# A change to a kernel

A Trainium2 kernel in raw Bass. Each change is traced through the code before it is run; then its result is given, and at the end why.

## The inputs

From the reference program:

~~~python
D_MODEL = 1024
BATCH = 1
SEQ = 1024
DEPTH = 1
DEC_BATCH = 8
DEC_SEQ = 16
PAST_LEN = 512
CHUNK = 64
MIX_W = D_MODEL // 2
N_BRANCH = 4
CONV_W = 4
EPS = 1e-6
S5_GROUP = 16
S5_GROUPS = MIX_W // S5_GROUP
S5_STATE = 64
GDN_HEADS = 4
GDN_DK = MIX_W // GDN_HEADS
GDN_DV = MIX_W // GDN_HEADS
LRU_BLOCKS = 8
LRU_BW = MIX_W // LRU_BLOCKS
LRU_C = 8.0
SSD_HEADS = 8
SSD_HEADDIM = MIX_W // SSD_HEADS
SSD_GROUPS = 2
SSD_STATE = 128
SSD_CONV_DIM = MIX_W + 2 * SSD_GROUPS * SSD_STATE
N_EXPERTS = 16
N_EXPERT_GROUPS = 4
EXPERTS_PER_GROUP = N_EXPERTS // N_EXPERT_GROUPS
TOP_K = 2
D_EXPERT = D_MODEL // 2
MOE_BLOCK = 128
IN_SPLITS = (MIX_W, 3 * MIX_W, MIX_W, GDN_HEADS, GDN_HEADS, MIX_W, MIX_W, MIX_W, SSD_CONV_DIM, SSD_HEADS, N_BRANCH * D_MODEL)
IN_COLS = sum(IN_SPLITS)
kernel_name = 'hybrid_streaming_encoder_step'
~~~

The reference program's inputs, by name, type and shape:

~~~text
x_prompt: float32 [1, 1024, 1024]
x_sample: float32 [8, 16, 1024]
c_prompt: float32 [1, 1024]
c_sample: float32 [8, 1024]
state_s5_re: float32 [1, 8, 32, 64]
state_s5_im: float32 [1, 8, 32, 64]
state_gdn: float32 [1, 8, 4, 128, 128]
cache_gdn_conv: float32 [1, 8, 3, 1536]
state_lru: float32 [1, 8, 512]
cache_lru_conv: float32 [1, 8, 3, 512]
state_ssd: float32 [1, 8, 8, 64, 128]
cache_ssd_conv: float32 [1, 8, 3, 1024]
norm_mix_w: float32 [1, 1024]
norm_moe_w: float32 [1, 1024]
norm_final_w: float32 [1024]
w_ada: float32 [1, 1024, 6144]
b_ada: float32 [1, 6144]
w_in: float32 [1, 1024, 9232]
s5_a_re: float32 [1, 32, 64]
s5_a_im: float32 [1, 32, 64]
s5_b_re: float32 [1, 32, 64, 16]
s5_b_im: float32 [1, 32, 64, 16]
s5_c_re: float32 [1, 32, 16, 64]
s5_c_im: float32 [1, 32, 16, 64]
s5_log_dt: float32 [1, 32]
s5_d: float32 [1, 512]
s5_w_glu: float32 [1, 512, 512]
gdn_conv_w: float32 [1, 4, 1536]
gdn_a_log: float32 [1, 4]
gdn_dt_bias: float32 [1, 4]
gdn_norm_w: float32 [1, 128]
lru_conv_w: float32 [1, 4, 512]
lru_conv_b: float32 [1, 512]
lru_w_a: float32 [1, 8, 64, 64]
lru_b_a: float32 [1, 512]
lru_w_x: float32 [1, 8, 64, 64]
lru_b_x: float32 [1, 512]
lru_lambda: float32 [1, 512]
ssd_conv_w: float32 [1, 4, 1024]
ssd_conv_b: float32 [1, 1024]
ssd_a_log: float32 [1, 8]
ssd_dt_bias: float32 [1, 8]
ssd_d: float32 [1, 8]
ssd_norm_w: float32 [1, 512]
w_branch: float32 [1, 4, 512, 1024]
w_out: float32 [1, 1024, 1024]
router_w: float32 [1024, 16]
router_bias: float32 [16]
moe_w_gate: float32 [1, 16, 1024, 512]
moe_w_up: float32 [1, 16, 1024, 512]
moe_w_down: float32 [1, 16, 512, 1024]
~~~

## The kernel

This version passes the check below. Parts that the changes do not touch are left out, as marked.

~~~python
from contextlib import ExitStack
import numpy as np
import concourse.bass as bass
from concourse import mybir
F32 = mybir.dt.float32
ALU = mybir.AluOpType
ACT = mybir.ActivationFunctionType
AX = mybir.AxisListType
P = 128
D = 1024
KD = D // P
NP_TOK, NSEQ, SLEN = 1024, 8, 16
T = NP_TOK + NSEQ * SLEN
N3 = T // 3
NT = T // P
MIX = D // 2
KM = MIX // P
GH, SH = 4, 8
NE = 16
BLK = 128
NB = -(-(2 * T + NE * (BLK - 1)) // BLK)
EPS = 1e-6
Q5 = 8
NQ = T // Q5
# ... lines 25 to 28 left out
ROUND = 12582912.0
# ... lines 30 to 45 left out
def plan_tiles():
# ... lines 47 to 61 left out
    names += [x for m in range(4) for x in (("lru_r", m, 0), ("lru_i", m, 1))]
    names += merge(2)
# ... lines 64 to 71 stand in the diff
        at[(name, m)] = (s, count[s])
        count[s] += 1
    return at
FILL = plan_tiles()
def plan_loads():
# ... lines 77 to 88 left out
    add(("ua", 0), ("s5_bc", 0), ("glu", 0))
    merge(0)
# ... lines 91 to 96 stand in the diff
def slot_count(a, g):
    n = 0
# ... lines 99 to 111 left out
def build(nc, A):
    with ExitStack() as ctx:
        def sb(name, shape):
            return ctx.enter_context(nc.sbuf_tensor(name, shape, F32))
        def sem(name):
            return ctx.enter_context(nc.semaphore(name))
# ... lines 118 to 123 left out
        hist = sb("hist", [P, 24 * 24])
# ... lines 125 to 133 left out
        ARENA = 46080
        arena = sb("arena", [P, ARENA])
        psum = ctx.enter_context(nc.psum_tensor("psum", [P, 8 * 512], F32))
        def cut(start, n):
            assert start + n <= ARENA
            return arena[:, start:start + n]
        W = [cut(0, 4096), cut(4096, 4096)]
        AW = [cut(at, 4096) for at in (0, 4096, 8192, 12288, 17408, 31232)]
        HT = cut(8192, KD * T).rearrange("p (k t) -> p k t", k=KD)
        Y = cut(17408, KM * T).rearrange("p (k t) -> p k t", k=KM)
        R0 = 22016
        MRG0 = 36864
        merged = cut(MRG0, KD * T).rearrange("p (k t) -> p k t", k=KD)
        X = cut(R0, KD * T).rearrange("p (k t) -> p k t", k=KD)
        def bank(b, n=512, w=1):
            return psum[:, 512 * b:512 * b + n]
        def pset(s):
            return psum[:, 1536 * s:1536 * (s + 1)].rearrange("p (b c) -> p b c", b=3)[:, :, 0:N3]
        def tri3(ap):
            return ap.rearrange("p (b c) -> p b c", b=3)
        def c_(name, a=0, n=None):
            o, w = CST[name]
            return cst[:, o + a:o + a + (w if n is None else n)]
        def v_(name, a=0, n=1):
            return vec[:, VEC[name][0] + a:VEC[name][0] + a + n]
        ident, ones = c_("ident"), c_("ones")
        mod3 = mod[:, :].rearrange("p (m s) -> p m s", s=9)
# ... lines 161 to 167 stand in the diff
        s_dve = sem("s_dve"); s_act = sem("s_act")
        s_phase = sem("s_phase")
        s_aw = [sem("s_aw%d" % i) for i in range(6)]
        s_cond = sem("s_cond"); s_ada = sem("s_ada"); s_mod = sem("s_mod")
        s_sq = sem("s_sq"); s_sq_used = sem("s_sq_used"); s_root = sem("s_root"); s_h = sem("s_h"); s_recip = sem("s_recip")
        s_cb = sem("s_cb"); s_conv = sem("s_conv")
        r_z = sem("r_z"); r_l = sem("r_l"); r_sg = sem("r_sg")
        s_sig = sem("s_sig"); s_acc = sem("s_acc")
        s_out = sem("s_out"); s_pstate = sem("s_pstate")
        c_bc = sem("c_bc"); c_cols = sem("c_cols"); c_diff = sem("c_diff"); c_exp = sem("c_exp")
        c_gram = sem("c_gram"); c_tok = sem("c_tok"); c_ops = sem("c_ops"); c_lk = sem("c_lk"); c_p = sem("c_p")
        c_ps = sem("c_ps"); c_d = sem("c_d"); c_x = sem("c_x"); c_w = sem("c_w"); c_nw = sem("c_nw"); c_u = sem("c_u")
        c_us = sem("c_us"); c_o = sem("c_o"); c_os = sem("c_os"); c_ut = sem("c_ut"); c_um = sem("c_um")
        c_s = sem("c_s"); c_ss = sem("c_ss")
        d_bc = sem("d_bc"); d_diff = sem("d_diff"); d_exp = sem("d_exp"); d_ops = sem("d_ops"); d_y = sem("d_y")
        d_ys = sem("d_ys"); d_bm = sem("d_bm"); d_s = sem("d_s"); d_ss = sem("d_ss"); d_gated = sem("d_gated")
        l_sp = sem("l_sp"); l_col = sem("l_col"); l_a = sem("l_a"); l_m = sem("l_m"); l_b = sem("l_b"); l_done = sem("l_done")
        a_mag = sem("a_mag"); a_th = sem("a_th"); a_sin = sem("a_sin"); a_u = sem("a_u"); a_wb = sem("a_wb")
        a_wt = sem("a_wt"); a_wc = sem("a_wc"); a_uc = sem("a_uc"); a_v = sem("a_v"); a_ve = sem("a_ve")
# ... lines 187 to 195 stand in the diff
        e_st = [sem("e_st%d" % i) for i in range(2)]
        f_y = [sem("f_y%d" % i) for i in range(2)]; f_f = sem("f_f"); f_t = sem("f_t"); f_x = sem("f_x")
        class Steps:
            def __init__(self, eng, own):
# ... lines 200 to 203 left out
            def then(self, ins, s=None):
                s = self.own if s is None else s
                self.tell(ins, s)
                self.eng.wait_ge(s, self.n[s.name])
        def end_phase(eng, n):
            eng.drain().then_inc(s_phase, 1)
            eng.wait_ge(s_phase, 3 * (n + 1))
        def wait_fill(eng, name, m):
            s, k = FILL[(name, m)]
            eng.wait_ge(s_fill[s], k + 1)
            return s
        def freed(eng, name, m):
            s, k = FILL[(name, m)]
            eng.wait_ge(s_free[s], k + 1)
        def wait_load(eng, a, g):
            s = SLOT[(a, g)]
            eng.wait_ge(s_w[s], 16 * slot_count(a, g))
            return W[s]
        block = ctx.enter_context(nc.Block())
# ... lines 223 to 263 left out
        assert Rs + CAW + T + 1024 + NQ + 2 * P <= MRG0
        sB4 = rows[:, 0:1024].rearrange("p (w q r c) -> p w q r c", w=2, q=4, c=32)
        sLAST = [small[:, 256 + 36 * w:292 + 36 * w].rearrange("p (q b) -> p q b", b=9) for w in range(4)]
        st = [cut(Rl + i * T, T) for i in range(4)]
# ... lines 268 to 274 stand in the diff
        btab = cut(G0 + 144 * 8, NB * NB)
        cmpA, cmpB = cut(31232, 576), cut(31232 + 576, 576)
        ones_row, mask_row, cum_row = cut(E0, T), cut(E0 + 2 * T, T), cut(E0 + 3 * T, T)
        htok = [cut(17408, D), cut(18432, D)]
        INT = mybir.dt.int32
        w12 = hist[:, 0:18].rearrange("p (k c) -> p k c", k=2)
        posf, posi = hist[:, 20:38], hist[:, 40:58].bitcast(INT)
        idxi = hist[:, 60:60 + NB].bitcast(INT)
        ecol = hist[0:16, 100:110]
# ... lines 284 to 290 stand in the diff
        xT = [cut(14336, D), cut(15360, D)]
        esg, ehid, ehT = cut(16384, 512), cut(16896, 512), cut(17408, 512)
        yb = [cut(17920, D), cut(18944, D)]
        yg = [[cut(12288 + 1024 * (2 * i + k), D) for k in range(2)] for i in range(2)]
        ff = [cut(16384, D), cut(17408, D)]
# ... lines 296 to 302 stand in the diff
        colK, colW, colL = small[:, 116:124], small[:, 124:132], small[:, 132:196]
        nexpa = small[0:16, 200:201]
        S5N = ["dt", "mag", "th", "sin", "cos", "den", "fre", "fim", "t0", "t1", "lre", "lim", "c1", "s1"]
# ... lines 306 to 310 left out
        def over(ap, n):
            return ap.unsqueeze(2).to_broadcast([ap.shape[0], ap.shape[1], n])
        def by(ap, n):
            return ap.unsqueeze(1).to_broadcast([ap.shape[0], n, ap.shape[1]])
        sq_no, sq_reader, root_no = {}, {}, {}
# ... lines 316 to 322 stand in the diff
                if i < terms - 1:
# ... lines 324 to 329 left out
        def pe_tile(pe, name, m, w, src, K):
            s, k = FILL[(name, m)]
            if k >= 1:
                pe.wait_ge(s_free[s], k)
# ... lines 334 to 338 left out
        def pe_group(pe, name, g, src, K, per):
            w = wait_load(pe, name, g).rearrange("p (m k c) -> p m k c", m=4096 // (K * P), k=K)
            for m in range(per):
                pe_tile(pe, name, per * g + m, w[:, m], src, K)
        def pe_sumsq(pe, name, m, sq):
            s, k = FILL[(name, m)]
            if k >= 1:
                pe.wait_ge(s_free[s], k)
            terms = sq_no[(name, m)]
            for i, q in enumerate(terms):
                pe.wait_ge(s_sq, q + 1)
                for n in range(3):
                    last = nc.tensor.matmul(pset(s)[:, n, :], ones, sq[q % 2][:, n * N3:(n + 1) * N3],
                                            start=(i == 0), stop=(i == len(terms) - 1))
                last.then_inc(s_sq_used if i < len(terms) - 1 else s_fill[s], 1)
        def act_sumsq(act, name, m, sq, srcs):
            for q, src in zip(sq_no[(name, m)], srcs):
                if q >= 2:
                    act.wait_ge(*sq_reader[q - 2])
                nc.scalar.activation(sq[q % 2], src, ACT.Square).then_inc(s_sq, 1)
        def act_root(St, name, m, dst, scale):
            s = wait_fill(St.eng, name, m)
            if root_no[(name, m)] >= 1:
                St.eng.wait_ge(s_recip, root_no[(name, m)])
            nc.scalar.activation(tri3(dst), pset(s), ACT.Sqrt, bias=c_("eps"), scale=scale).then_inc(s_free[s], 1)
        def dve_recip(V, name, m, rs, rt):
            freed(V.eng, name, m)
            V.then(nc.vector.reciprocal(rs, rt), s_recip)
        def dve_norm(V, x, h, aw, sh):
            for k in range(KD):
                V.then(nc.vector.tensor_tensor(h[:, k, :], x[:, k, :], V.rs, ALU.mult))
                nc.vector.tensor_scalar(h[:, k, 0:NP_TOK], h[:, k, 0:NP_TOK], aw[:, k, 0:1], sh[:, k, 0:1],
                                        ALU.mult, ALU.add)
                hs = seqs(h[:, k, :])
                V.then(nc.vector.tensor_tensor(hs, hs, over(aw[:, k, 1:9], SLEN), ALU.mult))
                V.then(nc.vector.tensor_tensor(hs, hs, over(sh[:, k, 1:9], SLEN), ALU.add),
                       s_h if k == KD - 1 else None)
        def cb_seq(c):
            return c[:, 3 + NP_TOK:CW].rearrange("p (b t) -> p b t", t=3 + SLEN)
        def act_conv_in(St, name, m, n, c):
# ... lines 379 to 381 left out
            ps, d = pset(s), c[n % 2]
# ... lines 383 to 393 left out
        def dve_conv(V, n, c, dst, wname, wt, ntile, bias=None):
# ... lines 395 to 413 left out
        MERGES = [1, 3, 2, 0]
# ... lines 415 to 423 left out
        def act_merge(act, k):
            at = MERGES.index(k) * KD
            for m in range(KD):
                s = wait_fill(act, "gate%d" % k, m)
                if at + m >= 2:
                    act.wait_ge(s_acc, at + m - 1)
                nc.scalar.activation(tri3(mg_sig[m % 2]), pset(s), ACT.Sigmoid).then_inc(s_free[s], 1)
        def dve_merge(V, k):
            for m in range(KD):
                freed(V.eng, "gate%d" % k, m)
                s = wait_fill(V.eng, "br%d" % k, m)
                dst = merged[:, m, :] if k == MERGES[0] else mg_tmp
                nc.vector.tensor_tensor(tri3(dst), tri3(mg_sig[m % 2]), pset(s), ALU.mult).then_inc(s_free[s], 1)
                freed(V.eng, "br%d" % k, m)
                if k == MERGES[0]:
                    V.eng.sem_inc(s_acc, 1)
# ... lines 440 to 459 stand in the diff
        def store_block(sp, j):
            sp.wait_ge(e_ya, j + 1)
            sp.wait_ge(e_yd, j + 1)
            sp.dma_start(y_rows[j * BLK:(j + 1) * BLK, :], yb[j % 2]).then_inc(e_st[j % 2], 16)
        @block.sync
        def _(sp):
            for dst, name in ((cst, "cst"), (vec, "vec"), (cond, "cT"), (hist, "hist"), (wrows, "wrows"), (wrouter, "wrouter")):
                sp.dma_start(dst[:, :], A[name]).then_inc(s_const, 16)
            for g, a in enumerate(ADA_SLOT):
                if g == ADA_EARLY:
                    sp.dma_start(X, A["xT"]).then_inc(s_x, 16)
                if a in ADA_SLOT[:g]:
                    sp.wait_ge(s_ada, g - ADA_SLOT[:g][::-1].index(a))
                sp.dma_start(AW[a], A["ada"][g]).then_inc(s_aw[a], 16)
            before = {a: ("ada", g) for g, a in enumerate(ADA_SLOT) if a < 2}
            for a, g, s in LOADS:
                if s in before:
# ... lines 477 to 479 left out
                    elif pa == "gdn_state":
                        sp.wait_ge(c_ss, NC7)
                        sp.dma_start(A["gdn_p"], cS).then_inc(s_pstate, 16)
                        sp.wait_ge(c_ss, NC7 + GH)
                        sp.dma_start(A["gdn_s"], W[s]).then_inc(s_pstate, 16)
                        sp.wait_ge(s_pstate, 32)
                    elif pa == "ssd_state":
                        sp.wait_ge(d_ss, NC7)
                        sp.dma_start(A["ssd_p"], dH).then_inc(s_pstate, 16)
                        sp.wait_ge(d_ss, NC7 + NSEQ)
                        sp.dma_start(A["ssd_s"], W[s]).then_inc(s_pstate, 16)
                        sp.wait_ge(s_pstate, 64)
                    elif pa == "lru_w":
                        sp.wait_ge(s_phase, 3 * 10)
                    elif pa == "s5_bc":
                        sp.wait_ge(s_phase, 3 * 12)
# ... lines 496 to 498 left out
                sp.dma_start(W[s], A[a][g]).then_inc(s_w[s], 16)
# ... lines 500 to 516 stand in the diff
                other = sp.value_load(eint[:, 3, j:j + 1], min_val=0, max_val=WSET)
                if j:
                    sp.wait_ge(e_d, j)
                sp.dma_start(arena[:, bass.ds(other, 12288)], A["moe"][bass.ds(nxt, 1)].rearrange("a p c -> (a p) c"),
                             cond=(new > 0)).then_inc(e_w[j % 2], 16)
                if j:
# ... lines 523 to 529 stand in the diff
            sp.wait_ge(s_out, 16 * 4)
        @block.tensor
        def _(pe):
            pe.wait_ge(s_const, 16 * 6)
# ... lines 534 to 544 left out
            pe.wait_ge(s_h, 1)
            s, k = FILL[("rows", 0)]
            pe.wait_ge(s_free[s], k) if k else None
            wr = wrows[:, :].rearrange("p (k c) -> p k c", k=KD)
# ... lines 549 to 562 left out
            for c in range(NT):
                t0 = c * P
                sample = c == NC7
                ck = lambda m: QKV[:, m, t0:t0 + P]
                hs = [slice(h * P, (h + 1) * P) for h in range(GH)]
# ... lines 568 to 664 left out
            for c in range(NT):
                t0 = c * P
# ... lines 667 to 730 left out
            for i in range(4):
# ... lines 732 to 739 left out
                for w in range(2):
                    for q in range(4):
                        dst = bank(2 + 2 * w + q // 2)[:, NQ * (q % 2):NQ * (q % 2 + 1)]
# ... lines 743 to 750 left out
                for q in range(4):
                    dst = psum[:, 256 * q:256 * (q + 1)]
# ... lines 753 to 759 left out
                for q in range(4):
# ... lines 761 to 763 left out
                    for h in range(2):
                        dst = bank(6 + j % 2)[:, NQ * h:NQ * (h + 1)]
# ... lines 766 to 774 left out
            for m in range(4):
                pe_tile(pe, "glu", m, wg[:, m], U, KM)
# ... lines 777 to 803 stand in the diff
            pe.wait_ge(m_pos, 1)
            for c in range(NT):
# ... lines 806 to 814 stand in the diff
                    pe.wait_ge(e_xc, j)
                for k in range(KD):
                    last = nc.tensor.transpose(bank(2 + k // 4)[:, P * (k % 4):P * (k % 4 + 1)],
                                               xg[j % 2][:, k * P:(k + 1) * P], ident)
                last.then_inc(e_xt, 1)
            turn_block(0)
            for j in range(NB):
# ... lines 822 to 845 left out
                for n in range(2):
                    for k in range(4):
                        last = nc.tensor.matmul(bank(6 + n), ehT[:, k * P:(k + 1) * P],
# ... lines 849 to 855 stand in the diff
                    pe.wait_ge(f_x, c - 1)
                for k in range(KD):
# ... lines 858 to 866 stand in the diff
            act.wait_ge(s_const, 16 * 6)
            S.then(nc.scalar.activation(cond[:, :], cond[:, :], ACT.Silu), s_cond)
            act.wait_ge(s_x, 16)
# ... lines 870 to 889 left out
            for c in range(NT):
# ... lines 891 to 896 left out
                for n in range(2 * LEV0[c], 2 * (LEV0[c] + LEV[c])):
                    f = n % 2
                    act.wait_ge(c_p, n + 1)
                    nc.scalar.activation(cPS[:, 256 * f:256 * (f + 1)], bank(7 * f)[:, 0:256], ACT.Copy).then_inc(c_ps, 1)
                act.wait_ge(c_u, c + (2 if sample else 1))
                nc.scalar.activation(cU, bank(7 if sample else 4), ACT.Copy).then_inc(c_us, 1)
# ... lines 903 to 988 left out
            for i in range(4):
# ... lines 990 to 992 left out
                nc.scalar.activation(wb[:, 1024:2048], psum[:, 2048:3072], ACT.Copy).then_inc(a_wc, 1)
# ... lines 994 to 996 left out
                for w, x0 in ((0, "s5_x0r"), (1, "s5_x0i")):
                    v = sV[w].rearrange("p (b q n) -> p b q n", b=2, q=2)
                    ps = psum[:, 1024 * (w + 1):1024 * (w + 2)].rearrange("p (b c) -> p b c", b=2)[:, :, 0:2 * NQ]
                    ps = ps.rearrange("p b (q n) -> p b q n", q=2)
# ... lines 1001 to 1026 left out
            for m in range(4):
                s = wait_fill(act, "glu", m)
                nc.scalar.activation(tri3(st[m]), pset(s), ACT.Sigmoid).then_inc(s_free[s], 1)
# ... lines 1030 to 1048 stand in the diff
                    act.wait_ge(e_u, j - 1)
                nc.scalar.activation(xT[j % 2], psum[:, 1024:2048], ACT.Copy).then_inc(e_xc, 1)
            act_turned(0)
            for j in range(NB):
# ... lines 1053 to 1059 left out
                if j >= 2:
                    act.wait_ge(e_st[j % 2], 16 * (j // 2))
# ... lines 1062 to 1089 stand in the diff
                for k in range(2):
                    pool.indirect_dma_start(out=yg[c % 2][k], out_offset=None, in_=y_rows,
                                            in_offset=bass.IndirectOffsetOnAxis(
                                                ap=posi[:, NT * k + c:NT * k + c + 1], axis=0)).then_inc(f_y[c % 2], 16)
        @block.vector
        def _(dve):
            V = Steps(dve, s_dve)
            tt, ts, stt = nc.vector.tensor_tensor, nc.vector.tensor_scalar, nc.vector.scalar_tensor_tensor
            dve.wait_ge(s_const, 16 * 6)
# ... lines 1099 to 1105 left out
            dve.wait_ge(s_x, 16)
# ... lines 1107 to 1113 left out
            ts(tri3(rowt[0][0:16]), pset(s)[0:16], v_("dtb")[0:16], None, ALU.add).then_inc(s_free[s], 1)
            freed(dve, "rows", 0)
            dve.sem_inc(r_z, 1)
# ... lines 1117 to 1135 left out
            for c in range(NT):
                t0 = c * P
# ... lines 1138 to 1204 left out
            for c in range(NT):
                t0 = c * P
# ... lines 1207 to 1326 left out
            for n in (1, 2, 4):
# ... lines 1328 to 1330 left out
                tmp = small[:, 256:256 + 16 * n].rearrange("p (j l) -> p j l", l=n)
# ... lines 1332 to 1431 left out
            for m in range(4):
                freed(dve, "glu", m)
                V.then(tt(Y[:, m, :], U[:, m, :], st[m], ALU.mult), a_gs)
# ... lines 1435 to 1450 stand in the diff
                s4 = src.rearrange("p (n j) -> p n j", j=4)
                si, sj = s4.unsqueeze(2).to_broadcast([P, n, 4, 4]), s4.unsqueeze(3).to_broadcast([P, n, 4, 4])
# ... lines 1453 to 1473 left out
            def pick_both(dst, src):
                V.then(tt(rtmp, src, first1, ALU.mult))
                V.then(nc.vector.reduce_sum(dst[:, 0, :], hd(rtmp, 9), axis=AX.X))
                V.then(tt(rsel, src, picked, ALU.mult))
                V.then(tt(rsel, rsel, rtmp, ALU.subtract))
# ... lines 1479 to 1485 stand in the diff
            V.then(ts(ecol[:, 1:2], ecol[:, 0:1], ROUND, None, ALU.subtract), m_nblk)
            dve.wait_ge(m_start, 1)
            V.then(tt(ecol[:, 2:3], bank(7)[0:16, 200:201], ecol[:, 1:2], ALU.add))
            V.then(ts(ecol[:, 3:4], bank(7)[0:16, 200:201], float(BLK), -1.0, ALU.mult, ALU.add))
            V.then(ts(cum_row[0:16], cum_row[0:16], ecol[:, 3:4], None, ALU.add))
            V.then(ts(cmpB[0:16, 0:NB], c_("block")[0:16], ecol[:, 2:3], None, ALU.is_ge), m_pos)
# ... lines 1492 to 1506 stand in the diff
            V.then(nc.vector.tensor_tensor_scan(erow[:, 3, :], erow[:, 4, :], erow[:, 2, :], 0.0, ALU.mult, ALU.add))
            V.then(ts(erow[:, 4, :], erow[:, 3, :], 0.5, -0.25, ALU.mult, ALU.add))
            V.then(ts(erow[:, 4, :], erow[:, 4, :], ROUND, None, ALU.add))
            V.then(ts(erow[:, 4, :], erow[:, 4, :], ROUND, None, ALU.subtract))
# ... lines 1511 to 1521 stand in the diff
                if j:
# ... lines 1523 to 1525 left out
                nc.vector.tensor_copy(ehT, bank(4)).then_inc(e_htc, 1)
                dve.wait_ge(e_d, j + 1)
# ... lines 1528 to 1534 stand in the diff
                if c >= 2:
                    dve.wait_ge(f_t, c - 1)
                V.then(ts(ff[c % 2], yg[c % 2][0], w12[:, 0, c:c + 1], None, ALU.mult))
# ... lines 1538 to 1542 left out
                if c < NT - 1:
                    V.then(tt(hd(ftmp, 8), hd(p8, 8), over(mod3[:, 40:48, 0], P), ALU.mult))
                else:
# ... lines 1546 to 1556 stand in the diff
def _constants():
    c = np.zeros((P, NCST), np.float32)
# ... lines 1559 to 1682 left out
~~~

## The check

Each version is built for the chip and then run in the instruction-level simulator with its race detector on. The run must end, and the outputs must be finite and agree with the reference within bounds. A version can fail by a data race, a semaphore race, a deadlock, NaN or inf, wrong values, a read of memory that it has not written, or a refusal by the build. The simulator fills memory that was never written with NaN and refuses most reads of bytes that still belong to an earlier tile. The race detector takes semaphore waits and drains, with what follows from them, as order. Queue order serves between TensorE's matmuls and transposes, except in the row-tile case below; on another engine it does not order a compute instruction's write after an earlier compute instruction's read, whatever the distance. It also counts as data races, when nothing orders them, two engines on one PSUM bank and 32-partition quadrant, reads included; two matmuls from different row tiles of one tiling mode into one bank and quadrant; and two Pool instructions in which different Q7 cores both read or both write the same 16 partitions, the cores being counted from each operand's start partition. A wait on an engine's compute instruction covers its earlier compute instructions. Most reads of SBUF or PSUM bytes last written under another tensor's name are refused, padding included.

## Change 1, to the kernel above

~~~diff
--- before.py
+++ after.py
@@ -64,8 +64,6 @@
     names += [("ua", m, m % 2) for m in range(4)]
     names += [("glu", m, m % 2) for m in range(4)]
     names += merge(0)
-    names += [("out", m, m % 2) for m in range(KD)]
-    names += [("ss_moe", 0, 0)]
     names += [("ss_final", 0, 0)]
     count, at = [0, 0], {}
     for name, m, s in names:
@@ -91,6 +89,7 @@
     add(("out", 0), ("out", 1))
     return loads
 LOADS = plan_loads()
+SLICES = [2, 0, 1]
 ADA_SLOT = [0, 1, 2, 3, 4, 5, 0, 1, 4, 5, 0, 1]
 ADA_EARLY = 4
 SLOT = {(a, g): s for a, g, s in LOADS}
@@ -161,7 +160,9 @@
         amul3 = amul[:, :].rearrange("p (w m s) -> p w m s", w=2, s=9)
         def seqs(ap):
             return ap[:, NP_TOK:T].rearrange("p (b t) -> p b t", t=SLEN)
-        s_const = sem("s_const"); s_x = sem("s_x"); s_xr = sem("s_xr")
+        s_const = sem("s_const"); s_x = sem("s_x"); s_xr = [sem("s_xr%d" % i) for i in range(3)]
+        o_fill = sem("o_fill"); o_free = sem("o_free"); o_x = sem("o_x"); o_sq = sem("o_sq"); o_acc = sem("o_acc")
+        o_ss = sem("o_ss"); o_root = sem("o_root"); o_rs = sem("o_rs"); o_mul = sem("o_mul"); o_h = sem("o_h"); o_lg = sem("o_lg"); o_lgc = sem("o_lgc")
         s_w = [sem("s_w%d" % i) for i in range(2)]
         s_fill = [sem("s_fillA"), sem("s_fillB")]
         s_free = [sem("s_freeA"), sem("s_freeB")]
@@ -187,9 +188,9 @@
         a_ca = sem("a_ca"); a_k = sem("a_k"); a_dd = sem("a_dd"); a_s = sem("a_s"); a_y = sem("a_y")
         a_g = sem("a_g"); a_gs = sem("a_gs"); a_mask = sem("a_mask"); a_fin = sem("a_fin")
         m_r = sem("m_r"); m_sc = sem("m_sc"); m_mask = sem("m_mask"); m_maskt = sem("m_maskt"); m_nblk = sem("m_nblk")
-        m_start = sem("m_start"); m_pos = sem("m_pos"); m_post = sem("m_post"); m_posi = sem("m_posi"); m_tab = sem("m_tab")
-        m_ht = sem("m_ht"); m_htok = sem("m_htok"); m_hst = [sem("m_hst%d" % i) for i in range(2)]; m_zero = sem("m_zero"); m_idz = sem("m_idz")
-        m_scat = sem("m_scat"); m_idl = sem("m_idl"); m_idt = sem("m_idt"); m_idx = sem("m_idx")
+        m_start = sem("m_start"); m_pos = sem("m_pos"); m_post = sem("m_post"); m_tab = sem("m_tab")
+        m_ht = sem("m_ht"); m_htok = sem("m_htok"); m_hst = [sem("m_hst%d" % i) for i in range(2)]; m_iota = sem("m_iota")
+        m_e0 = sem("m_e0"); m_at = sem("m_at"); m_oj = sem("m_oj"); m_or = sem("m_or"); m_idt = sem("m_idt"); m_idx = sem("m_idx")
         e_w = [sem("e_w%d" % i) for i in range(2)]; e_x = [sem("e_x%d" % i) for i in range(2)]
         e_xt = sem("e_xt"); e_xc = sem("e_xc"); e_g = sem("e_g"); e_u = sem("e_u"); e_sg = sem("e_sg"); e_hid = sem("e_hid")
         e_ht = sem("e_ht"); e_htc = sem("e_htc"); e_d = sem("e_d"); e_ya = sem("e_ya"); e_yd = sem("e_yd")
@@ -268,7 +269,12 @@
         E0 = 35328
         sq_e = [cut(E0, T), cut(E0 + T, T)]
         rs_e, rt_e = cut(E0 + 2 * T, T), cut(E0 + 3 * T, T)
-        res_tmp = cut(31232, P)
+        osq = [cut(31232 + N3 * i, N3) for i in range(2)]
+        oacc = [cut(31232 + N3 * (2 + i), N3) for i in range(2)]
+        ors, ort = cut(31232 + N3 * 4, N3), cut(31232 + N3 * 5, N3)
+        olg = cut(31232 + N3 * 6, N3)
+        res_tmp = cut(31232 + N3 * 7, P)
+        assert 31232 + N3 * 7 + P <= MRG0
         G0 = E0 + 4 * T + P
         scores, rsel, rank, picked, weight, first1, rtmp = [cut(G0 + 144 * i, 144) for i in range(7)]
         grp = cut(G0 + 144 * 7, 36 * 4)
@@ -284,7 +290,12 @@
         erow = hist[0:1, 120:120 + 8 * NB].rearrange("p (a j) -> p a j", j=NB)
         eint_at = hist[0:1, 540:540 + NB].bitcast(INT).rearrange("p (a j) -> p a j", j=NB)
         eint = hist[0:1, 400:400 + 4 * NB].bitcast(INT).rearrange("p (a j) -> p a j", j=NB)
-        islot = cut(G0 + 144 * 8 + NB * NB, BLK)
+        efirst = hist[0:1, 575:576].bitcast(INT)
+        lane = cut(G0 + 144 * 8 + NB * NB, BLK)
+        slot_j, slot_r = hist[:, 300:318], hist[:, 320:338]
+        at_j = cut(G0 + 144 * 8 + NB * NB + BLK, 18 * NB).rearrange("p (q j) -> p q j", j=NB)
+        at_r = cut(19456, 18 * BLK).rearrange("p (q r) -> p q r", r=BLK)
+        assert G0 + 144 * 8 + NB * NB + BLK + 18 * NB <= ARENA
         WSET = 31232
         wset = cut(0, 12288)
         xg = [cut(12288, D), cut(13312, D)]
@@ -296,7 +307,6 @@
         ftmp = cut(18432, D)
         h_rows = A["h_rows"]
         y_rows = A["y_rows"]
-        slot_token = A["slot_token"]
         mg_sig = [cut(R0, T), cut(R0 + T, T)]
         mg_tmp = cut(R0 + 2 * T, T)
         colG, colE, colB = small[:, 0:80], small[:, 96:112], small[:, 112:116]
@@ -316,7 +326,7 @@
         n_sq = used = 0
         for name, m, terms in ([("ss_mix", 0, KD)] + [("qkn", m, 1) for m in range(8)] +
                                [("gdn_ss", m, 1) for m in range(4)] + [("ssd_ss", 0, KM)] +
-                               [("ss_moe", 0, KD), ("ss_final", 0, KD)]):
+                               [("ss_final", 0, KD)]):
             root_no[(name, m)] = len(root_no)
             sq_no[(name, m)] = list(range(n_sq, n_sq + terms))
             for i in range(terms):
@@ -440,20 +450,24 @@
                     V.n[s_acc.name] = V.n.get(s_acc.name, 0) + 1
                 else:
                     V.then(nc.vector.tensor_tensor(merged[:, m, :], merged[:, m, :], mg_tmp, ALU.add), s_acc)
-        def dve_residual(V, name, m, gate, tmp):
-            s = wait_fill(V.eng, name, m)
-            ps, x = pset(s), X[:, m, :]
-            g = mod3[:, gate + m, :]
-            xa = x[:, 0:2 * N3].rearrange("p (b t) -> p b t", b=2)
-            nc.vector.scalar_tensor_tensor(out=xa, in0=ps[:, 0:2, :], scalar=g[:, 0:1], in1=xa, op0=ALU.mult, op1=ALU.add)
-            xb = x[:, 2 * N3:NP_TOK]
-            nc.vector.scalar_tensor_tensor(out=xb, in0=ps[:, 2, 0:NP_TOK - 2 * N3], scalar=g[:, 0:1], in1=xb,
-                                           op0=ALU.mult, op1=ALU.add)
-            t = tmp[:, 0:P].rearrange("p (b t) -> p b t", t=SLEN)
-            nc.vector.tensor_tensor(t, ps[:, 2, NP_TOK - 2 * N3:N3].rearrange("p (b t) -> p b t", t=SLEN),
-                                    over(g[:, 1:9], SLEN), ALU.mult).then_inc(s_free[s], 1)
-            freed(V.eng, name, m)
-            V.then(nc.vector.tensor_tensor(seqs(x), seqs(x), t, ALU.add))
+        def dve_residual(V, u, n, m):
+            V.eng.wait_ge(o_fill, u + 1)
+            ps, x = bank(u % 4), X[:, m, n * N3:(n + 1) * N3]
+            g = mod3[:, 16 + m, :]
+            if n < 2:
+                V.then(nc.vector.scalar_tensor_tensor(out=x, in0=ps[:, 0:N3], scalar=g[:, 0:1], in1=x,
+                                                      op0=ALU.mult, op1=ALU.add), o_x)
+                V.eng.sem_inc(o_free, 1)
+                return
+            w = NP_TOK - 2 * N3
+            xs = x[:, w:N3].rearrange("p (b t) -> p b t", t=SLEN)
+            t = res_tmp.rearrange("p (b t) -> p b t", t=SLEN)
+            V.then(nc.vector.tensor_tensor(t, ps[:, w:N3].rearrange("p (b t) -> p b t", t=SLEN),
+                                           over(g[:, 1:9], SLEN), ALU.mult))
+            V.then(nc.vector.scalar_tensor_tensor(out=x[:, 0:w], in0=ps[:, 0:w], scalar=g[:, 0:1], in1=x[:, 0:w],
+                                                  op0=ALU.mult, op1=ALU.add))
+            V.eng.sem_inc(o_free, 1)
+            V.then(nc.vector.tensor_tensor(xs, xs, t, ALU.add), o_x)
         LEV = [7] * 8 + [4]
         LEV0 = [7 * c for c in range(9)]
         NC7 = NT - 1
@@ -500,17 +514,17 @@
                 before[s] = (a, g)
                 if a == "out" and g == 1:
                     sp.wait_ge(s_phase, 3 * 13)
-                    sp.dma_start(X, A["xT"]).then_inc(s_xr, 16)
-            sp.wait_ge(m_zero, 1)
-            sp.dma_start(slot_token.rearrange("(p j) o -> p (j o)", p=P), cmpB[:, 0:NB]).then_inc(m_idz, 16)
+                    for n in SLICES:
+                        sp.dma_start(X[:, :, n * N3:(n + 1) * N3], A["xT"][:, :, n * N3:(n + 1) * N3]).then_inc(s_xr[n], 16)
             for c in range(NT):
-                sp.wait_ge(m_htok, c + 1)
-                sp.dma_start(h_rows[c * P:(c + 1) * P, :], htok[c % 2]).then_inc(m_hst[c % 2], 16)
-            sp.wait_ge(m_scat, 16 * 18)
-            sp.dma_start(islot[0:NB, :], slot_token.rearrange("(j p) o -> j (p o)", p=BLK)).then_inc(m_idl, 16)
-            sp.wait_ge(s_phase, 3 * 15)
-            e0 = sp.value_load(eint[:, 0, 0:1], min_val=0, max_val=NE - 1)
+                t0 = N3 * SLICES[c // 3] + P * (c % 3)
+                sp.wait_ge(m_htok, 2 * c + 2)
+                sp.dma_start(h_rows[t0:t0 + P, :], htok[c % 2]).then_inc(m_hst[c % 2], 16)
+            sp.wait_ge(m_e0, 1)
+            e0 = sp.value_load(efirst, min_val=0, max_val=NE - 1)
+            sp.wait_ge(m_ht, 2 * NT)
             sp.dma_start(wset, A["moe"][bass.ds(e0, 1)].rearrange("a p c -> (a p) c")).then_inc(e_w[1], 16)
+            sp.wait_ge(m_tab, 1)
             for j in range(NB - 1):
                 nxt = sp.value_load(eint[:, 1, j:j + 1], min_val=0, max_val=NE - 1)
                 new = sp.value_load(eint[:, 2, j:j + 1], min_val=0, max_val=1)
@@ -523,7 +537,7 @@
                     store_block(sp, j - 1)
             store_block(sp, NB - 2)
             store_block(sp, NB - 1)
-            sp.wait_ge(s_phase, 3 * 18)
+            sp.wait_ge(s_phase, 3 * 16)
             sp.dma_start(A["yT"], HT).then_inc(s_out, 16)
             for name, t in (("hist_out", hist_out), ("s5_out", s5_out), ("lru_out", lru_out)):
                 sp.dma_start(A[name], t[:, :]).then_inc(s_out, 16)
@@ -777,27 +791,64 @@
             end_phase(pe, 11)
             pe_merge(pe, 0)
             end_phase(pe, 12)
-            pe_group(pe, "out", 0, merged, KD, 4)
-            pe_group(pe, "out", 1, merged, KD, 4)
-            end_phase(pe, 13)
-            pe_sumsq(pe, "ss_moe", 0, sq_e)
-            pe.wait_ge(s_h, 2)
+            wo = [wait_load(pe, "out", g).rearrange("p (m k c) -> p m k c", m=4, k=KD) for g in range(2)]
+            def out_unit(u, n, m):
+                if u >= 4:
+                    pe.wait_ge(o_free, u - 3)
+                for k in range(KD):
+                    last = nc.tensor.matmul(bank(u % 4)[:, 0:N3], wo[m // 4][:, m % 4, k, :], merged[:, k, n * N3:(n + 1) * N3],
+                                            start=(k == 0), stop=(k == KD - 1))
+                last.then_inc(o_fill, 1)
+            def slice_norm(i):
+                pe.wait_ge(o_acc, KD * (i + 1))
+                if i:
+                    pe.wait_ge(o_lgc, i)
+                nc.tensor.matmul(bank(4)[:, 0:N3], ones, oacc[i % 2], start=True, stop=True).then_inc(o_ss, 1)
             wr = wrouter[:, :].rearrange("p (k c) -> p k c", k=KD)
-            for c in range(NT):
+            def slice_logits(i):
+                n = SLICES[i]
+                pe.wait_ge(o_h, KD * (i + 1))
                 for k in range(KD):
-                    last = nc.tensor.matmul(bank(7)[:, 16 * c:16 * c + 16], HT[:, k, c * P:(c + 1) * P], wr[:, k, :],
+                    last = nc.tensor.matmul(bank(4)[0:16, 0:N3], wr[:, k, :], HT[:, k, n * N3:(n + 1) * N3],
                                             start=(k == 0), stop=(k == KD - 1))
-            last.then_inc(m_r, 1)
-            for c in range(NT):
-                if c >= 2:
-                    pe.wait_ge(m_htok, c - 1)
-                for k in range(KD):
-                    last = nc.tensor.transpose(bank(2 * (c % 2) + k // 4)[:, P * (k % 4):P * (k % 4 + 1)],
-                                               HT[:, k, c * P:(c + 1) * P], ident)
+                last.then_inc(o_lg, 1)
+            def slice_scores(i):
+                pe.wait_ge(o_lgc, i + 1)
+                for c in range(3):
+                    o = 16 * (3 * SLICES[i] + c)
+                    last = nc.tensor.transpose(bank(7)[:, o:o + 16], olg[0:16, P * c:P * (c + 1)], ident[0:16, 0:16])
+                last.then_inc(m_r, 1)
+            def half_rows(i, h):
+                u = 6 * i + h
+                t0 = N3 * SLICES[i] + P * (h // 2)
+                if u >= 2:
+                    pe.wait_ge(m_htok, u - 1)
+                for k in range(4):
+                    last = nc.tensor.transpose(bank(5 + u % 2)[:, P * k:P * (k + 1)], HT[:, 4 * (h % 2) + k, t0:t0 + P], ident)
                 last.then_inc(m_ht, 1)
+            for i, n in enumerate(SLICES):
+                for m in range(KD):
+                    out_unit(KD * i + m, n, m)
+                    if i and m == 1:
+                        slice_norm(i - 1)
+                    if i and m == 5:
+                        slice_logits(i - 1)
+                    if i and m == 6:
+                        slice_scores(i - 1)
+                    if i and m == 7:
+                        half_rows(i - 1, 0)
+                    if i == 2 and m < 5:
+                        half_rows(0, m + 1)
+            slice_norm(2)
+            for h in range(1, 6):
+                half_rows(1, h)
+            slice_logits(2)
+            slice_scores(2)
+            for h in range(6):
+                half_rows(2, h)
             pe.wait_ge(m_mask, 1)
             for c in range(NT):
-                last = nc.tensor.transpose(psum[0:16, 2048 + P * c:2048 + P * (c + 1)], picked[:, 16 * c:16 * c + 16], ident)
+                last = nc.tensor.transpose(psum[0:16, P * c:P * (c + 1)], picked[:, 16 * c:16 * c + 16], ident)
             last.then_inc(m_maskt, 1)
             pe.wait_ge(m_nblk, 1)
             nc.tensor.matmul(bank(7)[0:16, 200:201], c_("before")[0:16], ecol[:, 1:2], start=True, stop=True).then_inc(m_start, 1)
@@ -806,9 +857,13 @@
                 nc.tensor.transpose(bank(7)[:, 16 * c:16 * c + 16], cum_row[0:16, c * P:(c + 1) * P], ident[0:16, 0:16])
             nc.tensor.matmul(bank(7)[0:1, 256:256 + NB], ones[0:16, 0:1], cmpB[0:16, 0:NB],
                              start=True, stop=True).then_inc(m_post, 1)
-            pe.wait_ge(m_idl, 16)
-            nc.tensor.transpose(bank(4)[:, 0:NB], islot[0:NB, :], ident[0:NB, 0:NB]).then_inc(m_idt, 1)
-            end_phase(pe, 14)
+            pe.wait_ge(m_oj, 1)
+            for k in range(2):
+                pe.wait_ge(m_or, k + 1)
+                for q in range(NT * k, NT * (k + 1)):
+                    last = nc.tensor.matmul(bank(4)[:, 0:NB], at_r[:, q, :], at_j[:, q, :], start=(q == 0), stop=(q == 2 * NT - 1))
+            last.then_inc(m_idt, 1)
+            pe.wait_ge(m_at, 1)
             def turn_block(j):
                 pe.wait_ge(e_x[j % 2], 16 * (j // 2 + 1))
                 if j:
@@ -849,7 +904,7 @@
                                                 arena[:, bass.ds(at + (8192 + 1024 * k + 512 * n), 512)],
                                                 start=(k == 0), stop=(k == 3))
                 last.then_inc(e_d, 1)
-            end_phase(pe, 15)
+            end_phase(pe, 13)
             for c in range(NT):
                 pe.wait_ge(f_f, c + 1)
                 if c >= 2:
@@ -858,9 +913,9 @@
                     last = nc.tensor.transpose(bank(2 * (c % 2) + k // 4)[:, P * (k % 4):P * (k % 4 + 1)],
                                                ff[c % 2][:, k * P:(k + 1) * P], ident)
                 last.then_inc(f_t, 1)
-            end_phase(pe, 16)
+            end_phase(pe, 14)
             pe_sumsq(pe, "ss_final", 0, sq_e)
-            end_phase(pe, 17)
+            end_phase(pe, 15)
         @block.scalar
         def _(act):
             S = Steps(act, s_act)
@@ -1030,19 +1085,64 @@
             end_phase(act, 11)
             act_merge(act, 0)
             end_phase(act, 12)
-            end_phase(act, 13)
-            act_sumsq(act, "ss_moe", 0, sq_e, [X[:, k, :] for k in range(KD)])
-            act_root(S, "ss_moe", 0, rt_e, 1.0 / D)
-            act.wait_ge(m_r, 1)
-            nc.scalar.activation(scores, bank(7)[:, 0:144], ACT.Sigmoid).then_inc(m_sc, 1)
-            for c in range(NT):
-                act.wait_ge(m_ht, c + 1)
+            def act_squares(i):
+                for m in range(KD):
+                    q = KD * i + m
+                    act.wait_ge(o_x, q + 1)
+                    if m == 0:
+                        if i >= 2:
+                            act.wait_ge(o_ss, i - 1)
+                        dst = oacc[i % 2]
+                    else:
+                        if m >= 3:
+                            act.wait_ge(o_acc, q - 1)
+                        elif i:
+                            act.wait_ge(o_acc, KD * i)
+                        dst = osq[m % 2]
+                    nc.scalar.activation(dst, X[:, m, SLICES[i] * N3:(SLICES[i] + 1) * N3], ACT.Square).then_inc(o_sq, 1)
+            def act_slice_root(i):
+                act.wait_ge(o_ss, i + 1)
+                if i:
+                    act.wait_ge(o_rs, i)
+                nc.scalar.activation(ort, bank(4)[:, 0:N3], ACT.Sqrt, bias=c_("eps"), scale=1.0 / D).then_inc(o_root, 1)
+            def act_shift(i):
+                n = SLICES[i]
+                w = NP_TOK - 2 * N3 if n == 2 else N3
+                for k in range(KD):
+                    act.wait_ge(o_mul, KD * i + k + 1)
+                    h = HT[:, k, n * N3:n * N3 + w]
+                    nc.scalar.activation(h, h, ACT.Identity, bias=mod3[:, 24 + k, 0:1]).then_inc(o_h, 1)
+            def act_logits(i):
+                act.wait_ge(o_lg, i + 1)
+                if i:
+                    act.wait_ge(m_r, i)
+                nc.scalar.activation(olg[0:16], bank(4)[0:16, 0:N3], ACT.Copy).then_inc(o_lgc, 1)
+            def act_half(i, h):
+                u = 6 * i + h
+                c = u // 2
+                act.wait_ge(m_ht, u + 1)
                 if c >= 2:
                     act.wait_ge(m_hst[c % 2], 16 * (c // 2))
-                nc.scalar.activation(htok[c % 2], psum[:, 1024 * (c % 2):1024 * (c % 2 + 1)], ACT.Copy).then_inc(m_htok, 1)
-            act.wait_ge(m_hst[0], 16 * 5)
-            act.wait_ge(m_hst[1], 16 * 4)
-            end_phase(act, 14)
+                nc.scalar.activation(htok[c % 2][:, 512 * (h % 2):512 * (h % 2 + 1)], bank(5 + u % 2), ACT.Copy).then_inc(m_htok, 1)
+            act_squares(0)
+            for i in range(2):
+                act_slice_root(i)
+                act_shift(i)
+                act_squares(i + 1)
+                act_logits(i)
+                act_half(i, 0)
+                if i == 1:
+                    for h in range(1, 6):
+                        act_half(0, h)
+            act_slice_root(2)
+            for h in range(1, 6):
+                act_half(1, h)
+            act_shift(2)
+            act_logits(2)
+            act.wait_ge(m_r, 3)
+            nc.scalar.activation(scores, bank(7)[:, 0:144], ACT.Sigmoid).then_inc(m_sc, 1)
+            for h in range(6):
+                act_half(2, h)
             def act_turned(j):
                 act.wait_ge(e_xt, j + 1)
                 if j >= 2:
@@ -1062,28 +1162,24 @@
                 nc.scalar.activation(yb[j % 2][:, 0:512], bank(6), ACT.Copy).then_inc(e_ya, 1)
             for i in range(2):
                 act.wait_ge(e_st[i], 16 * (NB // 2))
-            end_phase(act, 15)
-            end_phase(act, 16)
+            end_phase(act, 13)
+            end_phase(act, 14)
             act_sumsq(act, "ss_final", 0, sq_e, [X[:, k, :] for k in range(KD)])
             act_root(S, "ss_final", 0, rt_e, 1.0 / D)
-            end_phase(act, 17)
+            end_phase(act, 15)
         @block.gpsimd
         def _(pool):
-            pool.wait_ge(s_const, 16 * 6)
-            pool.wait_ge(m_idz, 16)
-            pool.wait_ge(m_posi, 1)
-            for k in range(2):
-                for c in range(NT):
-                    pool.indirect_dma_start(out=slot_token, out_offset=bass.IndirectOffsetOnAxis(
-                        ap=posi[:, NT * k + c:NT * k + c + 1], axis=0),
-                        in_=c_("token", c, 1), in_offset=None).then_inc(m_scat, 16)
-            pool.wait_ge(s_phase, 3 * 15)
+            pool.wait_ge(s_phase, 3 * 13)
+            nc.gpsimd.iota(lane, [[1, BLK]], base=0, channel_multiplier=0, allow_small_or_imprecise_dtypes=True).then_inc(m_iota, 1)
+            pool.wait_ge(m_hst[0], 16 * 5)
+            pool.wait_ge(m_hst[1], 16 * 4)
+            pool.wait_ge(m_idx, 1)
             for j in range(NB):
                 if j >= 2:
                     pool.wait_ge(e_xt, j - 1)
                 pool.indirect_dma_start(out=xg[j % 2], out_offset=None, in_=h_rows, in_offset=bass.IndirectOffsetOnAxis(
                     ap=idxi[:, j:j + 1], axis=0)).then_inc(e_x[j % 2], 16)
-            pool.wait_ge(s_phase, 3 * 16)
+            pool.wait_ge(s_phase, 3 * 14)
             for c in range(NT):
                 if c >= 2:
                     pool.wait_ge(f_f, c - 1)
@@ -1435,16 +1531,34 @@
             end_phase(dve, 11)
             dve_merge(V, 0)
             end_phase(dve, 12)
-            dve.wait_ge(s_xr, 16)
-            for m in range(KD):
-                dve_residual(V, "out", m, 16, res_tmp)
-            end_phase(dve, 13)
-            dve_recip(V, "ss_moe", 0, rs_e, rt_e)
-            V.rs = rs_e
-            dve_norm(V, X, HT, amul3[:, 1], mod3[:, 24:32, :])
-            V.then(nc.vector.memset(cmpB[:, 0:NB], 0.0), m_zero)
+            def dve_slice_norm(i):
+                n = SLICES[i]
+                t0, w = n * N3, NP_TOK - 2 * N3 if n == 2 else N3
+                dve.wait_ge(o_root, i + 1)
+                V.then(nc.vector.reciprocal(ors, ort), o_rs)
+                if n == 2:
+                    xs, hs = X[:, :, NP_TOK:T], HT[:, :, NP_TOK:T]
+                    hq = hs.rearrange("p k (b t) -> p k b t", t=SLEN)
+                    V.then(tt(hs, xs, by(ors[:, w:N3], KD), ALU.mult))
+                    V.then(tt(hq, hq, amul3[:, 1, :, 1:9].unsqueeze(3).to_broadcast([P, KD, NSEQ, SLEN]), ALU.mult))
+                    V.then(tt(hq, hq, mod3[:, 24:32, 1:9].unsqueeze(3).to_broadcast([P, KD, NSEQ, SLEN]), ALU.add))
+                for k in range(KD):
+                    stt(out=HT[:, k, t0:t0 + w], in0=X[:, k, t0:t0 + w], scalar=amul3[:, 1, k, 0:1], in1=ors[:, 0:w],
+                        op0=ALU.mult, op1=ALU.mult).then_inc(o_mul, 1)
+            for i, n in enumerate(SLICES):
+                dve.wait_ge(s_xr[n], 16)
+                for m in range(KD):
+                    dve_residual(V, KD * i + m, n, m)
+                    dve.wait_ge(o_sq, KD * i + m + 1)
+                    if m:
+                        V.then(tt(oacc[i % 2], oacc[i % 2], osq[m % 2], ALU.add), o_acc)
+                    else:
+                        dve.sem_inc(o_acc, 1)
+                        V.n[o_acc.name] = V.n.get(o_acc.name, 0) + 1
+                    if i and m == 1:
+                        dve_slice_norm(i - 1)
+            dve_slice_norm(2)
             V.then(nc.vector.memset(ones_row[0:16], 1.0))
-            dve.wait_ge(m_idz, 16)
             dve.wait_ge(m_sc, 1)
             V.then(tt(hd(rsel, 9), hd(scores, 9), by(v_("rbias", 0, NE), 9), ALU.add))
             def ranks(dst, src, n):
@@ -1479,7 +1593,7 @@
                 V.then(nc.vector.reduce_sum(dst[:, 1, :], hd(rsel, 9), axis=AX.X))
             pick_both(w12, weight)
             dve.wait_ge(m_maskt, 1)
-            V.then(nc.vector.tensor_copy(mask_row[0:16], psum[0:16, 2048:2048 + T]))
+            V.then(nc.vector.tensor_copy(mask_row[0:16], psum[0:16, 0:T]))
             V.then(nc.vector.tensor_tensor_scan(cum_row[0:16], ones_row[0:16], mask_row[0:16], 0.0, ALU.mult, ALU.add))
             V.then(ts(ecol[:, 0:1], cum_row[0:16, T - 1:T], 1.0 / BLK, (BLK - 1.0) / BLK - 0.498, ALU.mult, ALU.add))
             V.then(ts(ecol[:, 0:1], ecol[:, 0:1], ROUND, None, ALU.add))
@@ -1492,15 +1606,19 @@
             dve.wait_ge(m_post, 1)
             V.then(nc.vector.tensor_copy(cmpA[:, 0:144], bank(7)[:, 0:144]))
             V.then(ts(erow[:, 0, :], bank(7)[0:1, 256:256 + NB], NE - 1.0, None, ALU.min))
+            V.then(nc.vector.tensor_copy(efirst, erow[:, 0, 0:1]), m_e0)
             pick_both(posf.rearrange("p (k c) -> p k c", k=2), cmpA[:, 0:144])
-            V.then(nc.vector.tensor_copy(posi, posf), m_posi)
-            ei, ej = erow[:, 0, :], erow[:, 0, :]
-            big = btab[0:1].rearrange("p (j i) -> p j i", i=NB)
-            V.then(tt(big, ei.unsqueeze(1).to_broadcast([1, NB, NB]), ej.unsqueeze(2).to_broadcast([1, NB, NB]), ALU.is_le))
-            V.then(stt(out=big, in0=big, scalar=100.0, in1=ei.unsqueeze(1).to_broadcast([1, NB, NB]),
-                       op0=ALU.mult, op1=ALU.add))
-            V.then(nc.vector.tensor_reduce(erow[:, 1, :], big, AX.X, ALU.min))
-            V.then(ts(erow[:, 1, :], erow[:, 1, :], NE - 1.0, None, ALU.min))
+            V.then(ts(slot_j, posf, 1.0 / BLK, 0.5 / BLK - 0.5, ALU.mult, ALU.add))
+            V.then(ts(slot_j, slot_j, ROUND, None, ALU.add))
+            V.then(ts(slot_j, slot_j, ROUND, None, ALU.subtract))
+            V.then(stt(out=slot_r, in0=slot_j, scalar=-float(BLK), in1=posf, op0=ALU.mult, op1=ALU.add))
+            V.then(tt(at_j, by(c_("block")[:, 0:NB], 2 * NT), over(slot_j, NB), ALU.is_equal))
+            a4 = at_j.rearrange("p (k c) j -> p k c j", k=2)
+            V.then(tt(a4, a4, c_("token").unsqueeze(1).unsqueeze(3).to_broadcast([P, 2, NT, NB]), ALU.mult), m_oj)
+            dve.wait_ge(m_iota, 1)
+            for k in range(2):
+                h = slice(NT * k, NT * (k + 1))
+                V.then(tt(at_r[:, h, :], by(lane, NT), over(slot_r[:, h], BLK), ALU.is_equal), m_or)
             V.then(nc.vector.memset(erow[:, 2, :], 1.0))
             V.then(tt(erow[:, 2, 1:NB], erow[:, 0, 1:NB], erow[:, 0, 0:NB - 1], ALU.not_equal))
             V.then(nc.vector.memset(erow[:, 4, :], 1.0))
@@ -1511,11 +1629,18 @@
             V.then(stt(out=erow[:, 4, :], in0=erow[:, 4, :], scalar=-2.0, in1=erow[:, 3, :], op0=ALU.mult, op1=ALU.add))
             V.then(ts(erow[:, 3, :], erow[:, 4, :], float(WSET), None, ALU.mult))
             V.then(ts(erow[:, 5, :], erow[:, 3, :], -1.0, float(WSET), ALU.mult, ALU.add))
-            V.then(nc.vector.tensor_copy(eint, erow[:, 0:4, :]))
-            V.then(nc.vector.tensor_copy(eint_at[:, 0, :], erow[:, 5, :]), m_tab)
+            V.then(nc.vector.tensor_copy(eint_at[:, 0, :], erow[:, 5, :]), m_at)
             dve.wait_ge(m_idt, 1)
             V.then(nc.vector.tensor_copy(idxi, bank(4)[:, 0:NB]), m_idx)
-            end_phase(dve, 14)
+            V.then(nc.vector.tensor_copy(posi, posf))
+            ei, ej = erow[:, 0, :], erow[:, 0, :]
+            big = btab[0:1].rearrange("p (j i) -> p j i", i=NB)
+            V.then(tt(big, ei.unsqueeze(1).to_broadcast([1, NB, NB]), ej.unsqueeze(2).to_broadcast([1, NB, NB]), ALU.is_le))
+            V.then(stt(out=big, in0=big, scalar=100.0, in1=ei.unsqueeze(1).to_broadcast([1, NB, NB]),
+                       op0=ALU.mult, op1=ALU.add))
+            V.then(nc.vector.tensor_reduce(erow[:, 1, :], big, AX.X, ALU.min))
+            V.then(ts(erow[:, 1, :], erow[:, 1, :], NE - 1.0, None, ALU.min))
+            V.then(nc.vector.tensor_copy(eint, erow[:, 0:4, :]), m_tab)
             for j in range(NB):
                 dve.wait_ge(e_sg, j + 1)
                 dve.wait_ge(e_u, j + 1)
@@ -1528,7 +1653,7 @@
                 if j >= 2:
                     dve.wait_ge(e_st[j % 2], 16 * (j // 2))
                 nc.vector.tensor_copy(yb[j % 2][:, 512:1024], bank(7)).then_inc(e_yd, 1)
-            end_phase(dve, 15)
+            end_phase(dve, 13)
             for c in range(NT):
                 for k in range(2):
                     dve.wait_ge(f_y[c % 2], 32 * (c // 2 + 1))
@@ -1546,11 +1671,11 @@
                     V.then(tt(ftmp.rearrange("p (k b t) -> p k b t", k=8, b=8), p8.rearrange("p (k b t) -> p k b t", k=8, b=8),
                               mod3[:, 40:48, 1:9].unsqueeze(3).to_broadcast([P, 8, 8, SLEN]), ALU.mult))
                 V.then(tt(xc, xc, hd(ftmp, 8), ALU.add), f_x)
-            end_phase(dve, 16)
+            end_phase(dve, 14)
             dve_recip(V, "ss_final", 0, rs_e, rt_e)
             for k in range(KD):
                 V.then(stt(out=HT[:, k, :], in0=X[:, k, :], scalar=v_("norm_final", k), in1=rs_e, op0=ALU.mult, op1=ALU.mult))
-            end_phase(dve, 17)
+            end_phase(dve, 15)
 def _outs():
     return {"yT": (P, KD, T), "hist_out": (P, 24 * 27), "s5_out": (P, 288), "lru_out": (P, 36),
             "gdn_p": (P, 512), "gdn_s": (P, 4096), "ssd_p": (P, 512), "ssd_s": (P, 4096)}
~~~

### Trace

1. Hunks in order.
 - `plan_tiles`: drops the `out` and `ss_moe` tiles.
 - `SLICES = [2, 0, 1]`.
 - Semaphores: `s_xr` becomes three, a set of `o_*` is added, and `m_zero`, `m_idz`, `m_scat`, `m_idl`, `m_posi` give way to `m_iota`, `m_e0`, `m_at`, `m_oj`, `m_or`.
 - Buffers: `osq`, `oacc`, `ors`, `ort`, `olg`, `res_tmp` from 31232, then `efirst`, `lane`, `slot_j`, `slot_r`, `at_j`, `at_r`. `slot_token` goes.
 - `sq_no` loses `ss_moe`.
 - `dve_residual`: works per unit on banks `u % 4`.
 - SP: X in slices, h_rows stores by slice, early `e0` load, phase wait 3*16.
 - PE: `out_unit`, `slice_norm`, `slice_logits`, `slice_scores`, `half_rows`, one-hot matmuls.
 - ACT: squares, root, shift, logits, halves.
 - Pool: iota into `lane`, with the scatter removed.
 - DVE: `dve_slice_norm`, interleaved residual, slot arithmetic, reordered table.
 - Phases 13 to 17 become 13 to 15.

2. Constants. T = 1152, N3 = 384, NT = 9, KD = 8. NB = ceil((2304 + 2032)/128) = ceil(33.875) = 34. E0 = 35328, so G0 = 35328 + 4608 + 128 = 40064.

3. Phase numbers. `end_phase(eng, 12)` ends at 39 = 3*13, 13 at 42, 14 at 45 and 15 at 48. Pool's 3*13 and 3*14, and SP's 3*13 and 3*16, match these counts. This closes.

4. Norm semaphores. `root_no` for `ss_final` falls by one together with the removed `dve_recip`. `sq_no` loses 8 terms and `act_sumsq` loses the same 8. `sq_reader` is built in omitted lines from the same list. The dropped `s_h` wait of 2 goes with the dropped `dve_norm`. This closes.

5. Small hist fields. `erow` is hist 120:392 on partition 0. `slot_j` 300:318 and `slot_r` 320:338 lie in its rows 5 and 6. Is row 5 written while the slots are live? `erow[:, 5, :]` is written after the `at_r` products, each of which `V.then` waits for. `eint` ends at 536, `eint_at` at 574, and `efirst` takes 575 of 576. This closes.

6. The 31232 region. `osq` spans 31232:32000, `oacc` 32000:32768, `ors` and `ort` reach 33536, `olg` reaches 33920 and `res_tmp` reaches 34048. All of it is below MRG0 = 36864. `cmpA` and `cmpB` reuse part of it only after `m_sc`, which follows `m_r` 3, which follows the PE's last norm. This closes.

7. `at_r` spans 19456:21760, in Y's old place and clear of `htok` (17408:19456) and X (22016). `yb[1]` overlaps it from 18944, but it is written only after expert matmuls that follow the one-hot matmuls in PE order. This closes.

8. `lane` starts at G0 + 1152 + 1156 = 42372 and ends at 42500. `merged` is `cut(MRG0, KD * T)`, 36864:46080, so `lane` lies inside it. The writer is
 `pool.wait_ge(s_phase, 3 * 13)` followed at once by `nc.gpsimd.iota(lane, ...)`.
 The reader is `out_unit`, with `merged[:, k, n * N3:(n + 1) * N3]`. For i = 0, n = 2 and k = 4 it reads 36864 + 4608 + 768 = 42240 to 42624, which contains 42372:42500 on all 128 partitions. Is the iota ordered after those matmuls? Its only wait is phase 12, which the PE passes just before unit 0. The PE waits on no `m_iota` before unit 0 either. `m_iota` is waited for only by the DVE before `at_r`, and that orders later reads of `lane`, not earlier reads of `merged`. All eight units of slice 2 read these bytes. Nothing orders the write against them: a data race, and corrupted projection inputs where the write lands first. Slice 0 (columns 0:384) and slice 1 (384:768) do not touch columns 900:1028 of k = 4, so the conflict is with the first slice alone.

9. The other overlays on `merged`. `at_j` at 42500:43112 is written by the DVE after `m_post`, long after the last unit. `scores` at 40064 follows `m_r` 3, which the PE gives after unit 23. `mask_row` and `cum_row` follow `m_maskt`. `ones_row` spans 35328:36480, below `merged`. Only `lane` is early.

10. DVE and ACT interleave. First slice, i = 0: the DVE does unit m and waits `o_sq` m+1, and `act_squares(0)` answers for m = 0..7. `o_acc` reaches 8 and `o_sq` reaches 8. For m = 3 the ACT waits `o_acc` 2, given after m = 1. This closes for i = 0.

11. i = 1. The PE runs units 8 and 9, then `slice_norm(0)` with `o_acc` 8 met, and `o_ss` = 1. The ACT runs `act_slice_root(0)`, giving `o_root` = 1, then `act_shift(0)`, whose first wait is `act.wait_ge(o_mul, KD * i + k + 1)` = 1. `o_mul` comes only from `dve_slice_norm(0)`, which the DVE calls at `if i and m == 1`. Before that, at m = 0, the DVE executes `dve.wait_ge(o_sq, KD * i + m + 1)` = 9. The ninth `o_sq` is the first square of `act_squares(1)`, placed after `act_shift(0)` on the ACT. So the ACT waits on the DVE's `o_mul` while the DVE waits on the ACT's `o_sq`. Nothing else raises either one: a deadlock on every schedule, reached once slice 2 is finished.

12. PSUM in the projection. Units use banks 0 to 3, norm and logits bank 4, halves 5 and 6, scores 7. `o_free` u-3 covers the reader of unit u-4. In the slice-2 residual the PSUM reads precede `sem_inc(o_free, 1)` through `V.then`. This closes.

13. SP's early `wset` load (0:12288) covers the `out` weights and part of HT. It waits `m_ht` 18 = 6*3 halves, after every matmul that reads them. The second set at 31232:43520 follows `m_tab`, which comes after `m_idt` and the `btab` reads. This closes.

14. h_rows. `m_htok` 2c+2 matches two halves per chunk. `m_hst` totals are 5*16 and 4*16, and Pool waits for both before gathering. The Trainium skill's DMA page asks for the full completion count before a dependent DMA, and these waits give it.

15. Weighing. There are two structural faults. The deadlock of step 11 is certain, but it is met only after the eight units of the first slice. The conflict of step 8 is between the iota, issued as soon as phase 12 ends, and matmuls of units 0 to 7 in that same stretch. Both accesses execute before the DVE and ACT stall, and no schedule gives them an ordering wait. A detector that checks accesses as they run should report the race first. If reports wait for the end of the run, the hang would show instead. The forecast is a data race on the arena bytes 42372:42500, with the deadlock as the close second.

Verdict before the run: it fails with a data race (chance of passing: 2 in 100).

### Result

The version failed with a data race.

~~~text
RaceCondition: Single-core race (core 0)
READ(arena) without proper synchronization with prior op WRITE(arena) which is Pool instruction #6, but this READ is only synchronized with Pool instructions through #4.
Prior Instruction I-15900 :  PL Iota wait:S[s_phase]>=39 out=[dt.float32@arena_set+42372:[[46080, 128], [1, 128]]] pattern=[[1, 128]] base=0 channel_multiplier=0  update:S[m_iota]++1
Current Instruction I-6996 :  PE Matmult out=[dt.float32@psum_set:[[4096, 128], [1, 384]]] in=[dt.float32@arena_set+42240:[[46080, 128], [1, 384]], dt.float32@arena_set+4608:[[46080, 128], [1, 128]]] start_tensor_calc=False stop_tensor_calc=False tile_size=(128, 128) tile_position=(0, 0) 
~~~

## Trying a fix

Step 8 found this race: Pool's Iota at 42372 waits only for `s_phase` 39, while the Matmult reads from 42240. Waiting for all 24 `o_fill` counts orders it. Step 11's deadlock remains; `act_logits`, after all squares, and the misordered `act_half` calls also block PE. ACT must follow PE's order.

~~~diff
--- before.py
+++ after.py
@@ -1086,6 +1086,6 @@
             act_merge(act, 0)
             end_phase(act, 12)
-            def act_squares(i):
-                for m in range(KD):
+            def act_squares(i, ms):
+                for m in ms:
                     q = KD * i + m
                     act.wait_ge(o_x, q + 1)
@@ -1125,14 +1125,17 @@
                     act.wait_ge(m_hst[c % 2], 16 * (c // 2))
                 nc.scalar.activation(htok[c % 2][:, 512 * (h % 2):512 * (h % 2 + 1)], bank(5 + u % 2), ACT.Copy).then_inc(m_htok, 1)
-            act_squares(0)
-            for i in range(2):
-                act_slice_root(i)
-                act_shift(i)
-                act_squares(i + 1)
-                act_logits(i)
-                act_half(i, 0)
-                if i == 1:
-                    for h in range(1, 6):
-                        act_half(0, h)
+            act_squares(0, range(KD))
+            for i in range(1, 3):
+                for m in range(KD):
+                    act_squares(i, [m])
+                    if m == 1:
+                        act_slice_root(i - 1)
+                        act_shift(i - 1)
+                    if m == 5:
+                        act_logits(i - 1)
+                    if m == 7:
+                        act_half(i - 1, 0)
+                    if i == 2 and m < 5:
+                        act_half(0, m + 1)
             act_slice_root(2)
             for h in range(1, 6):
@@ -1171,4 +1174,5 @@
         def _(pool):
             pool.wait_ge(s_phase, 3 * 13)
+            pool.wait_ge(o_fill, 3 * KD)
             nc.gpsimd.iota(lane, [[1, BLK]], base=0, channel_multiplier=0, allow_small_or_imprecise_dtypes=True).then_inc(m_iota, 1)
             pool.wait_ge(m_hst[0], 16 * 5)
~~~

`o_fill` reaches exactly 24, and no unit needs Pool. Squares 0 and 1 of each new slice now precede the root, so the DVE reaches `dve_slice_norm`. Logits after square 5 release `slice_scores` before unit 7, and halves run in the order of `u`, as `m_ht` and `m_htok` count them. The remaining risk is in lines never reached yet: the left-out `block` constant on all partitions, or an overlay in the expert stage. A pass is more likely than not. Chance of passing: 73 in 100.

The patched version passed the check.

The pass bears out both patched places together; neither was run alone, and the patched version was not run on a chip. Order is really added, so the patch cures the race and the hangs. The iota gives up its overlap with the projection: only units 0 to 7 read its bytes, so a count of 8 would serve. The forecast's doubt about `block` rested on left-out lines. No other printed place needs mending.

## Why change 1 failed

The deciding rule is that a read and a write of the same bytes by two engines need a wait between them. The Trainium skill's overview calls unsynced concurrent access to the same memory a real hazard. On a chip, an early iota would put 0..127 into the projection's input, so a chip is harmed too.

Before the change `islot` held the same bytes, but SP loaded it only after `sp.wait_ge(m_scat, 16 * 18)`. That wait followed `m_posi`, itself after the projection.

For the hangs the rule is that a wait must not need an increment that its own engine's later code makes possible. PE's `slice_scores(0)` waits for `o_lgc` 1, but ACT ran `act_logits(0)` only after `act_squares(1)`, which needs `o_x` 16 and so unit 15, placed after `slice_scores(0)` on PE. Following PE's order on ACT breaks each such cycle.

The trace in hindsight. The forecast was right, and step 8 decided it.

Step 14 is false: "`m_htok` 2c+2 matches two halves per chunk". The totals match, but ACT runs `act_half(0, 0)`, then `act_half(1, 0)`, so the second increment would belong to chunk 3. That call waits for `m_ht` 7, while PE's `half_rows(0, 3)` waits for `m_htok` 2.

Step 15's "There are two structural faults" is false as well. Besides the race and the deadlock of step 11, the order of the halves and the late `act_logits` each close a cycle.

The failing run stopped at the race and showed none of these cycles; they follow from the code. The patched version has none of them: squares 0 and 1 come before the root, logits after square 5, and `act_half(1, 0)` after the halves of slice 0. The result settles step 15's doubt: the race was reported first.

Step 7 has one wrong number: `yb[1]` starts at 18944, but it overlaps `at_r` only in 19456:19968. The order that the step gives for that overlap holds.

To carry over. When a scratch tile overlaid on a live buffer gets a new early writer on another engine, check that its wait covers the last reader of those bytes. Where per-item work is interleaved over engines, compare the item order on each, not only the totals, and do not stop at the first cycle found.
